# A change to a kernel

A Trainium2 kernel in Tile. Each change is traced through the code before it is run; then its result is given, and at the end why.

## The inputs

From the reference program:

~~~python
D_MODEL = 1024
BATCH = 1
SEQ = 256
DEPTH = 2
N_A_LAYERS = DEPTH // 2
N_B_LAYERS = DEPTH - N_A_LAYERS
EPS = 1e-6
NEG_INF = -1e30
ROPE_THETA = 10000.0
GLA_HEADS = 4
GLA_DK = D_MODEL // (2 * GLA_HEADS)
GLA_DV = D_MODEL // GLA_HEADS
GLA_GATE_RANK = 16
GLA_TAU = 16.0
GLA_CHUNK = 64
GLA_IN = 2 * GLA_HEADS * GLA_DK + 2 * GLA_HEADS * GLA_DV + GLA_GATE_RANK
NSA_HEADS = 16
NSA_KV_HEADS = 4
NSA_GROUP = NSA_HEADS // NSA_KV_HEADS
NSA_HEAD_DIM = D_MODEL // NSA_HEADS
CMP_BLOCK = 32
CMP_STRIDE = 16
CMP_HIDDEN = 4 * NSA_HEAD_DIM
SEL_BLOCK = 64
SEL_TOPK = 16
WINDOW = 512
NSA_QCHUNK = 32
NSA_IN = NSA_HEADS * NSA_HEAD_DIM + 3 * NSA_HEADS
NSA_KV_OUT = 6 * NSA_KV_HEADS * NSA_HEAD_DIM
FORCE_SCORE = 1e4
FFN_DIM = 2816
CONV_WIDTH = 3
gather_blocks = jax.vmap(jax.vmap(lambda blocks, ix: blocks[ix]))
DEPTH_2 = 1
CHUNK = 64
N_META = 16
D_MIX = D_MODEL
M_HEADS = 4
M_HEAD_DIM = (D_MIX // 2) // M_HEADS
M_WIDTH = M_HEADS * M_HEAD_DIM
CONV_W = 4
F_HEADS = 8
def setup_inputs(seed=0):
    out = dict(first_inputs(seed))
    for name, value in second_inputs(seed + 1).items():
        if name != "x":
            out[name + "_2"] = value
    return out
def setup_inputs(seed=0):
    import zlib
    import numpy as np
    out = dict(_drawn_inputs(seed))
    spreads = {}
    factors = {'gla_norm': 3.693,
     'kv_norm': 8.0,
     'cmp_pe_k': 8.0,
     'cmp_pe_v': 6.925,
     'norm_mix_2': 4.118,
     'b_igate_2': 64.0,
     'm_out_norm_2': 21.805,
     'f_q_norm_2': 8.0,
     'f_k_norm_2': 8.0,
     'norm_ffn_2': 22.996}
    for name, (base, spread) in spreads.items():
        noise = np.random.default_rng([zlib.crc32(name.encode()), seed]).standard_normal(out[name].shape)
        drawn = base * np.exp(spread * noise) if base else spread * noise
        out[name] = __import__('jax').numpy.asarray(drawn.astype(out[name].dtype))
    for name, factor in factors.items():
        out[name] = (out[name] * factor).astype(out[name].dtype)
    return out
~~~

## The kernel

This version passes the check below. Parts that the changes do not touch are left out, as marked.

~~~python
from contextlib import ExitStack
import concourse.bass as bass
import concourse.tile as tile
from concourse import mybir
F32 = mybir.dt.float32
F32R = mybir.dt.float32r
BF = mybir.dt.bfloat16
I32 = mybir.dt.int32
U32 = mybir.dt.uint32
AF = mybir.ActivationFunctionType
ALU = mybir.AluOpType
AX = mybir.AxisListType.X
PSUM = bass.MemoryType.PSUM
D = 1024
KT = 8
T = 256
NMETA = 16
L2 = T + NMETA
FF = 2816
NF = FF // 128
EPS = 1e-6
NEG = -1e30
class Pack:
    def __init__(self):
        self.parts, self.at, self.n = [], {}, 0
    def add(self, name, a):
        import numpy as np
        a = np.asarray(a, dtype=np.float32).reshape(128, -1)
        self.at[name] = (self.n, self.n + a.shape[1])
        self.n += a.shape[1]
        self.parts.append(a)
# ... lines 32 to 36 left out
MASKED = (16, 8, 4, 2, 1)
def prep(inp):
# ... lines 39 to 48 left out
        return np.ascontiguousarray(w.reshape(k // 256, 2, 128, f // 512, 512).transpose(3, 0, 2, 1, 4)).reshape(f // 512 * (k // 256), 128, 1024)
    A = {}
# ... lines 51 to 57 stand in the diff
        P0.add(f"conv{l}", cw.reshape(4, 2, NF, 128).transpose(3, 2, 1, 0))
    A["c0"] = P0.array()
    w = g["gla_w_in"][0]
    wa = np.concatenate([w[:, 3072:3088], z((D, 112), w.dtype)], axis=1)
# ... lines 62 to 64 left out
    A["gla_o"] = tunits(g["gla_w_o"][0])
    PG = Pack()
# ... lines 67 to 84 left out
    PN = Pack()
    half = 32
    inv = (np.float32(10000.0) ** (-np.arange(half, dtype=np.float32) / np.float32(half))).astype(np.float32)
    ang = np.arange(T, dtype=np.float32)[None, :] * inv[:, None]
    PN.add("cos", np.tile(np.cos(ang), (4, 1)))
    PN.add("sin", np.tile(np.sin(ang), (4, 1)))
# ... lines 91 to 120 left out
    PM = Pack()
# ... lines 122 to 139 left out
    A["p_v"] = g["peer_v_2"][0].reshape(128, 128, D)
    at = {"c0": P0.at, "cg": PG.at, "cn": PN.at, "cm": PM.at}
    A["x"] = g["x"].reshape(T, D)
    return A, at
# ... lines 144 to 149 stand in the diff
        self.k = 0
        self.bg = []
        self.ctiles = {}
        self.right = None
        self.wp = self.pool("w")
# ... lines 155 to 160 stand in the diff
        self.k += 1
        kw = {}
        if tag:
            kw["tag"] = tag
        if bufs:
            kw["bufs"] = bufs
        return pool.tile(shape, dt, name=f"{tag or 'v'}_{self.k}", **kw)
    def ps(self):
        self.k += 1
        return self.pp.tile([128, 512], F32, name=f"ps_{self.k}", tag="ps")
# ... lines 171 to 175 left out
    def cc(self, what, src="c0"):
        a, b = self.at[src][what]
        return self.ctiles[src][:, a:b]
    def tick(self, n=1):
        for _ in range(n):
            while self.bg:
                try:
                    next(self.bg[0])
                    break
                except StopIteration:
                    self.bg.pop(0)
    def drain(self):
        while self.bg:
            self.tick()
    def unit(self, ap):
        nc = self.nc
        raw = self.t(self.wp, [128, 1024], F32, tag="raw", bufs=self.RAW)
        nc.sync.dma_start(raw, ap)
        hi = self.t(self.wp, [128, 1024], F32R, tag="whi", bufs=self.SPL)
        nc.scalar.activation(hi, raw, AF.Copy)
        lo = self.t(self.wp, [128, 1024], F32R, tag="wlo", bufs=self.SPL)
        nc.vector.tensor_sub(lo, raw, hi.bitcast(F32))
        return hi, lo
    def split(self, hi, lo, src):
        self.nc.scalar.activation(hi, src, AF.Copy)
        self.nc.vector.tensor_sub(lo, src, hi.bitcast(F32))
    def mm3(self, o, lh, ll, rh, rl, first, last):
        nc = self.nc
        nc.tensor.matmul(o, lh, rh, start=first, stop=False)
        nc.tensor.matmul(o, lh, rl, start=False, stop=False)
        nc.tensor.matmul(o, ll, rh, start=False, stop=last)
    def unit_w(self, ap, xh, xl, n, o):
        hi, lo = self.unit(ap)
# ... lines 209 to 221 stand in the diff
        for g in range(units.shape[0] // 4):
            ps = [self.ps() for _ in tt]
            for u in range(4):
                hi, lo = self.unit(units[4 * g + u])
                for j in range(2):
                    k = 2 * u + j
                    s = slice(512 * j, 512 * j + 512)
                    for o, (a, _) in zip(ps, tt):
                        a = slice(a, a + 128)
# ... lines 231 to 236 stand in the diff
        y = self.t(pool, [rows, n], tag=f"ny{n}", bufs=2)
        q = self.t(pool, [rows, n], tag=f"nq{n}", bufs=2)
        nc.vector.tensor_scalar(v, v, scale, EPS, op0=ALU.mult, op1=ALU.add)
        yi, vi = y.bitcast(I32), v.bitcast(I32)
        nc.vector.tensor_scalar(yi, vi, 1, None, op0=ALU.logical_shift_right)
        nc.vector.tensor_scalar(yi, yi, -1, 1597463007, op0=ALU.mult, op1=ALU.add)
        for _ in range(3):
            nc.vector.tensor_mul(q, y, y)
            nc.vector.scalar_tensor_tensor(q, q, -0.5, v, op0=ALU.mult, op1=ALU.mult)
            nc.vector.scalar_tensor_tensor(y, q, 1.5, y, op0=ALU.add, op1=ALU.mult)
        return y
    def open_right(self, gains, extra=()):
        self.right = ExitStack()
        self.rp = self.pool(f"right{self.k}", self.right, "right")
        self.gains = {}
        for g in gains:
            t = self.gains[g] = self.t(self.rp, [128, D])
            i = GAINS.index(g)
            self.nc.scalar.dma_start(t, self.A["gains"][i:i + 1].to_broadcast([128, D]))
    def close_right(self):
        self.right.close()
    def xt(self, pool=None, n=T, tag="xt"):
        return [self.t(pool or self.ap, [128, KT, n], F32R, tag=tag + c, bufs=1) for c in "hl"]
    def turn_half(self, xn, hi, lo, k, at):
        p = self.ps()
        for j in range(4):
            self.nc.tensor.transpose(p[:, j * 128:(j + 1) * 128], xn[:, j * 128:(j + 1) * 128], self.ident)
        src = p.rearrange("p (k t) -> p k t", k=4)
        self.split(hi[:, k:k + 4, at:at + 128], lo[:, k:k + 4, at:at + 128], src)
# ... lines 266 to 357 stand in the diff
        for t in range(2):
            for g in range(2):
# ... lines 360 to 366 stand in the diff
            for g in range(2):
                nrm.stat(t, g)
            nrm.start(t)
            for g in range(2):
                nrm.turn(t, g)
    def gla(self):
        nc = self.nc
        with ExitStack() as es:
# ... lines 375 to 380 left out
            xh, xl = self.xh, self.xl
# ... lines 382 to 390 left out
            levels = (128, 64, 32) + MASKED
            E = {}
            bf = b.rearrange("p h t -> p (h t)")
            kf = qk[:, 0].rearrange("p h t -> p (h t)")
            qf = qk[:, 1].rearrange("p h t -> p (h t)")
            def view(a, m):
                return a.rearrange("p (n u m) -> p n u m", u=2, m=m)
            def decays():
                z = self.t(sp, [128, 4, T])
                mn = self.t(sp, [128, 4, T])
                for h2 in range(2):
                    pz = self.ps()
                    for j in range(2):
# ... lines 404 to 407 left out
                        nc.vector.tensor_scalar(mn[:, h], zs, ba[:, h:h + 1], 0.0, op0=ALU.add, op1=ALU.min)
                nc.scalar.activation(z, z, AF.Exp, scale=-1.0)
                nc.scalar.activation(z, z, AF.Ln, bias=1.0)
                nc.vector.tensor_sub(z, mn, z)
# ... lines 412 to 426 stand in the diff
                    self.bg.append(decays())
                    return
                w, h = divmod(i - 1, 4)
                if w == 0:
                    nc.scalar.activation(qk[:, 0, h], p[:, :T], AF.Copy)
                else:
                    nc.scalar.activation(qk[:, 1, h], p[:, :T], AF.Copy, scale=128.0 ** -0.5)
# ... lines 434 to 436 left out
            self.drain()
# ... lines 438 to 440 left out
            oh, ol = self.xt(sp)
            ss = self.t(sp, [128, 8])
            def products(m):
# ... lines 444 to 464 left out
                else:
                    mask = self.cc(f"m{m}", "cg") if m else self.ident
                    for t in range(2):
                        p = self.ps()
                        for h in range(4):
                            s = slice(t * 128, t * 128 + 128)
                            nc.tensor.matmul(p[:, h * 128:(h + 1) * 128], kk[:, h, s], qq[:, h, s], start=True, stop=True)
                        nc.vector.copy_predicated(att[:, t * 4:t * 4 + 4], mask[:, None, :].bitcast(U32).to_broadcast([128, 4, 128]),
# ... lines 473 to 482 stand in the diff
                    prev = m
                    yield
# ... lines 485 to 487 left out
                for t in range(2):
                    for h2 in range(2):
                        p = po[t, h2] = self.ps()
                        for j in range(2):
# ... lines 492 to 494 left out
                                nc.tensor.matmul(o, attx[:, h], v[:, 0, h * 256:(h + 1) * 256], start=True, stop=False)
                            nc.tensor.matmul(o, att[:, t * 4 + h], v[:, t, h * 256:(h + 1) * 256], start=not t, stop=True)
# ... lines 497 to 503 stand in the diff
                        nc.vector.scalar_tensor_tensor(on[:, t, s], po[t, h // 2][:, (h % 2) * 256:(h % 2 + 1) * 256], r[:, t * 4 + h:t * 4 + h + 1],
                                                       gg[:, s], op0=ALU.mult, op1=ALU.mult)
                    yield
                for t in range(2):
                    nc.vector.tensor_mul(on[:, t, :512], on[:, t, :512], rg[:, t, :512])
                    self.turn_half(on[:, t, :512], oh, ol, 0, t * 128)
                    yield
            def evac_b(g, ps):
                for t in range(2):
                    s = slice((g % 2) * 512, (g % 2) * 512 + 512)
                    if g < 2:
                        nc.scalar.activation(v[:, t, s], ps[t], AF.Copy)
                    else:
                        nc.scalar.activation(rg[:, t, s], ps[t], AF.Silu)
            self.bg.append(attention())
            self.gemm_t(self.A["gla_b"], xh, xl, self.TT, evac_b)
            self.drain()
            for t in range(2):
# ... lines 522 to 529 stand in the diff
            gh = self.t(sp, [128, NF, T], F32R)
            gl = self.t(sp, [128, NF, T], F32R)
            cw = self.cc(f"conv{l}").rearrange("p (f u j) -> p f u j", u=2, j=4)
            def evac(i, p):
                if i == 0:
                    self.close_right()
                    nrm.append(after())
# ... lines 537 to 547 left out
            nrm = []
            self.gemm_w(self.A[f"up{l}"], self.xh, self.xl, T, evac, per=2)
            nrm = nrm[0]()
            ps = [[self.ps() for _ in range(2)] for _ in range(2)]
            def prod(f, t, g):
                hi, lo = un[f]
                s, w = slice(t * 128, t * 128 + 128), slice(512 * g, 512 * g + 512)
                self.mm3(ps[t][g], gh[:, f, s], gl[:, f, s], hi[:, w], lo[:, w], f == 0, f == NF - 1)
            un = {}
# ... lines 557 to 572 left out
            for f in last:
                prod(f, 1, 0)
            self.add_half(nrm, 1, 0, ps[1][0])
            nrm.turn(0, 0)
            prod(last[0], 1, 1)
            prod(last[1], 1, 1)
            nrm.turn(0, 1)
            prod(last[2], 1, 1)
# ... lines 581 to 588 stand in the diff
        return lambda: self.Norm(self, self.x, [("kv", self.kh, self.kl), ("mix1", self.xh, self.xl)])
    def nsa(self):
        nc = self.nc
        cn = lambda n: self.cc(n, "cn")
# ... lines 593 to 602 stand in the diff
            nc.gpsimd.tensor_copy(bid, self.ident)
            xh, xl, kh, kl = self.xh, self.xl, self.kh, self.kl
# ... lines 605 to 609 left out
            kT = self.t(sp, [128, 2, 2, T])
            qT = self.t(sp, [128, 8, T])
            qr = self.t(sp, [128, 8, T])
            vs = self.t(sp, [128, 2, 512])
            gt = self.t(sp, [128, 2, 48])
            pcT = self.t(sp, [128, 2, T])
            oh, ol = self.xt(sp)
            def rope(dst, raw):
                p = self.ps()
                nc.tensor.matmul(p, cn("rot"), raw.rearrange("p j t -> p (j t)"), start=True, stop=True)
                u = self.t(sp, [128, 2, T], tag="rp", bufs=1)
                nc.vector.tensor_mul(u, p.rearrange("p (j t) -> p j t", j=2), cn("sin")[:, None, :].to_broadcast([128, 2, T]))
                nc.gpsimd.tensor_mul(dst, raw, cn("cos")[:, None, :].to_broadcast([128, 2, T]))
                nc.vector.tensor_add(dst, dst, u)
            def rope_later(*a):
# ... lines 625 to 632 stand in the diff
                    nc.tensor.matmul(p, cn(f"dup{e}"), raw.rearrange("p j t -> p (j t)"), start=True, stop=True)
                    src = p.rearrange("p (j b s u) -> p j b s u", j=2, b=16, u=2)
                    for par in range(2):
                        r = slice(64 * par, 64 * par + 64)
                        for i in range(2):
                            nc.vector.tensor_add(xx[i][:, :512].rearrange("p (j e b s) -> p j e b s", j=2, e=2, s=8)[r, :, e],
# ... lines 639 to 658 stand in the diff
                if n == "k":
                    for u in range(2):
                        nc.tensor.matmul(p[:, :64], cn("w2k")[:, u * 128:(u + 1) * 128], gT[:, u], start=u == 0, stop=u == 1)
                    for par in range(2):
                        r = slice(64 * par, 64 * par + 64)
# ... lines 664 to 674 left out
                for j in range(2):
                    nc.vector.tensor_mul(vblk[:, 4 * j:4 * j + 4],
# ... lines 677 to 693 stand in the diff
                a = slice(t * 128, t * 128 + 128)
                for k in range(KT):
                    s = slice(k * 128, k * 128 + 48)
                    self.mm3(p[:, t * 48:(t + 1) * 48], xh[:, k, a], xl[:, k, a], hi[:, s], lo[:, s], k == 0, k == KT - 1)
            gf = gt.rearrange("p t c -> p (t c)")
# ... lines 699 to 705 stand in the diff
                for i in range(2):
                    for g in range(2):
                        f = 2 * i + g
                        nc.tensor.matmul(pc[i][32 * f:32 * f + 32, :T], kc[:, j].rearrange("p u n -> p (u n)"), qT[:, 4 * j + f],
                                         start=True, stop=True, tile_position=(0, 32 * f))
                    a = slice(64 * i, 64 * i + 64)
                    nc.scalar.activation(ct[a], pc[i][a, :T], AF.Copy)
# ... lines 713 to 800 left out
            def heads(a, b):
                for h in range(a, b):
                    scores(h)
                    yield
                    if h >= 2:
                        values(h - 2)
                    if h >= 1:
                        turned(h - 1)
                    yield
                if b == 16:
                    values(14)
                    turned(15)
# ... lines 813 to 831 stand in the diff
        meta = self.t(self.rp, [NMETA, D])
        nc.scalar.dma_start(meta, self.A["meta"])
        def make():
            ss = self.t(self.rp, [NMETA, 1])
            sq = self.t(self.rp, [NMETA, D])
            nc.scalar.activation(sq, meta, AF.Square, accum_out=ss)
            r = self.rstd(self.rp, ss, 1, 1.0 / D)
# ... lines 839 to 845 left out
    def mix2(self):
        nc = self.nc
        cm = lambda n: self.cc(n, "cm")
        with ExitStack() as es:
            sp = self.pool("mix2", es)
            self.consts("cm", sp)
            bcm = self.t(sp, [128, 128], BF)
            bid = self.t(sp, [128, 128], BF)
            nc.gpsimd.tensor_copy(bcm, cm("causal"))
            nc.gpsimd.tensor_copy(bid, self.ident)
            sel = self.t(sp, [128, 12], F32R)
            nc.vector.tensor_copy(sel, cm("sel"))
# ... lines 858 to 864 stand in the diff
            gT = self.t(sp, [128, 3, 128])
            ones = self.t(sp, [128, L2])
            nc.gpsimd.memset(ones, 1.0)
            fkT = self.t(sp, [128, 4, L2])
            fqT = self.t(sp, [128, 4, T])
            fv = self.t(sp, [128, 3, 512])
            mT = self.t(sp, [128, 8, L2])
# ... lines 872 to 874 left out
            yh, yl = self.xt(sp)
            E = [self.t(sp, [128, 4, T]) for _ in range(3)]
# ... lines 877 to 931 left out
            def evac_w(i, p):
                if i == 0:
                    self.bg.append(gates(p))
                    return
                i -= 1
                w = cq[:, i]
                o = self.t(sp, [128, L2], tag="cv", bufs=2)
                s = p[:, :L2]
                nc.scalar.activation(o, s, AF.Copy, scale=w[:, 3:4])
                for j in (2, 1, 0):
                    d = 3 - j
                    nc.vector.scalar_tensor_tensor(o[:, d:], s[:, :L2 - d], w[:, j:j + 1], o[:, d:], op0=ALU.mult, op1=ALU.add)
                nc.scalar.activation(mT[:, i], o, AF.Silu)
# ... lines 945 to 1025 left out
            def foxes():
                for h in range(10):
                    if h < 8:
                        fox(h)
                    if 2 <= h:
                        fox_v(h - 2)
                    if 1 <= h < 9:
                        fox_t(h - 1)
                    yield
            def mlstm():
                dn = self.t(sp, [128, 8])
                ss = self.t(sp, [128, 8])
                e = self.t(sp, [128, 8])
                po = []
                for t in range(2):
                    for h in range(4):
# ... lines 1042 to 1050 left out
                        sq = self.t(sp, [128, 128], tag="msq", bufs=2)
# ... lines 1052 to 1055 left out
                nc.vector.tensor_add(e.rearrange("p (t h) -> p t h", t=2), gT[:, 1:, 32:36], gT[:, 1:, 96:100])
                nc.scalar.activation(e, e, AF.Exp, scale=-1.0)
                nc.vector.scalar_tensor_tensor(dn, dn, -1.0, dn, op0=ALU.mult, op1=ALU.max)
                nc.vector.tensor_max(dn, dn, e)
# ... lines 1060 to 1066 stand in the diff
                        s = so[:, t, h * 128:(h + 1) * 128]
                        nc.vector.scalar_tensor_tensor(s, po[t * 2 + h // 2][:, (h % 2) * 129:(h % 2) * 129 + 128],
                                                       r[:, t * 4 + h:t * 4 + h + 1], s, op0=ALU.mult, op1=ALU.mult)
# ... lines 1070 to 1079 left out
            def evac_fv(g, ps):
                for i in range(3):
                    nc.scalar.activation(fv[:, i], ps[i], AF.Copy)
            def evac_mv(g, ps):
                for i in range(3):
                    nc.scalar.activation(mv[:, i, :, :128], ps[i].rearrange("p (h d) -> p h d", h=4), AF.Copy)
            def evac_mo(g, ps):
                for i in range(2):
# ... lines 1088 to 1107 stand in the diff
        x, xh, xl = self.x, self.xh, self.xl
        with ExitStack() as es:
            hp = self.pool("peerh", es)
            sp = self.pool("peer", es)
            i128 = self.t(sp, [128, 128, NB], BF)
            nc.gpsimd.iota(i128, pattern=[[1, 128], [0, NB]], base=0, channel_multiplier=0, allow_small_or_imprecise_dtypes=True)
            iT = self.t(sp, [128, T], BF)
# ... lines 1115 to 1133 left out
            def v_load(c, bufs=2):
                un = self.unit(self.A["p_v"][c])
# ... lines 1136 to 1142 left out
            def v_chunk(c):
                un, w = v_load(c)
# ... lines 1145 to 1170 left out
            with ExitStack() as es2:
# ... lines 1172 to 1208 left out
                def finish():
# ... lines 1210 to 1255 left out
                    rest = self.t(kp, [128, T], tag="ex", bufs=1)
# ... lines 1257 to 1262 left out
                qT = {}
# ... lines 1264 to 1280 left out
                self.drain()
            hb = self.pool("peerh2", es)
            op = self.pool("onehot", es)
            def phase(fs, half=None):
                n = len(fs)
# ... lines 1286 to 1292 stand in the diff
            phase(U(32, 48), 0)
            phase(V(0, 32))
            H.pop(0)
# ... lines 1296 to 1307 left out
def tile_network(tc, A, at, out):
    with ExitStack() as es:
# ... lines 1310 to 1318 stand in the diff
    import numpy as np
    import concourse.bacc as bacc
    from concourse.bass_utils import run_bass_kernel_spmd
    arrays, at = prep(inputs)
    nc = bacc.Bacc("TRN2", target_bir_lowering=False, num_devices=1)
    arrays = {"in_" + k: np.ascontiguousarray(v) for k, v in arrays.items()}
    A = {k[3:]: nc.dram_tensor(k, v.shape, mybir.dt.from_np(v.dtype), kind="ExternalInput").ap() for k, v in arrays.items()}
# ... lines 1326 to 1330 left out
~~~

## The check

Each version is built for the chip and then run in the instruction-level simulator with its race detector on. The run must end, and the outputs must be finite and agree with the reference within bounds. A version can fail by a data race, a semaphore race, a deadlock, NaN or inf, wrong values, a read of memory that it has not written, or a refusal by the build. The simulator fills memory that was never written with NaN and refuses most reads of bytes that still belong to an earlier tile. Tile gives a tile its slot at its first write; tiles of one tag take their slots in the order in which the code first writes them, while other ready work may be reordered; a deadlock over slots is found when the kernel is built. The race detector takes semaphore waits and drains, with what follows from them, as order. Queue order serves between TensorE's matmuls and transposes, except in the row-tile case below; on another engine it does not order a compute instruction's write after an earlier compute instruction's read, whatever the distance. It also counts as data races, when nothing orders them, two engines on one PSUM bank and 32-partition quadrant, reads included; two matmuls from different row tiles of one tiling mode into one bank and quadrant; and two Pool instructions in which different Q7 cores both read or both write the same 16 partitions, the cores being counted from each operand's start partition. A wait on an engine's compute instruction covers its earlier compute instructions. Most reads of SBUF or PSUM bytes last written under another tensor's name are refused, padding included.

## Change 1, to the kernel above

~~~diff
--- before.py
+++ after.py
@@ -51,7 +51,6 @@
     p = np.arange(128)[:, None]
     c = np.arange(128)[None, :]
     P0 = Pack()
-    P0.add("ident", (p == c))
     P0.add("b_alpha", cols(g["gla_b_alpha"][0]))
     for l in range(2):
         cw = np.stack([g["ffn_conv_w"][l][j] for j in range(3)] + [g["ffn_conv_b"][l]])
@@ -144,6 +143,7 @@
 class Net:
     RAW, SPL = 4, 4
     TT = ((0, 128), (128, 128))
+    TM = ((0, NMETA), (NMETA, 128), (NMETA + 128, 128))
     def __init__(self, tc, A, at, stack):
         self.tc, self.nc, self.A, self.at = tc, tc.nc, A, at
         self.es = stack
@@ -155,6 +155,12 @@
         self.cp = self.pool("c")
         self.ap = self.pool("act")
         self.pp = stack.enter_context(tc.tile_pool(name="ps", bufs=8, space=PSUM))
+        self.ident = self.t(self.cp, [128, 128])
+        self.neg = self.t(self.cp, [128, 8])
+        self.nc.gpsimd.memset(self.ident, 0.0)
+        self.nc.gpsimd.affine_select(self.ident, self.ident, pattern=[[-1, 128]], compare_op=ALU.not_equal, fill=1.0, base=0,
+                                     channel_multiplier=1)
+        self.nc.gpsimd.memset(self.neg, -0.5)
     def pool(self, name, stack=None, side=None):
         return (stack or self.es).enter_context(self.tc.tile_pool(name=name, bufs=1, side=side, reuse_waits="tile"))
     def t(self, pool, shape, dt=F32, tag=None, bufs=None):
@@ -209,13 +215,13 @@
         for k in range(KT):
             s = slice(k * 128, (k + 1) * 128)
             self.mm3(o, hi[:, s], lo[:, s], xh[:, k, :n], xl[:, k, :n], k == 0, k == KT - 1)
-    def gemm_w(self, units, xh, xl, n, evac, per=1):
+    def gemm_w(self, units, xh, xl, n, evac, per=1, ticks=1):
         p = None
         for i in range(units.shape[0]):
             if i % per == 0:
                 p = self.ps()
             self.unit_w(units[i], xh, xl, n, p[:, (i % per) * n:(i % per) * n + n])
-            self.tick()
+            self.tick(ticks)
             if i % per == per - 1:
                 evac(i // per, p)
     def gemm_t(self, units, xh, xl, tt, evac):
@@ -231,6 +237,11 @@
                         self.mm3(o, xh[:, k, a], xl[:, k, a], hi[:, s], lo[:, s], k == 0, k == KT - 1)
                 self.tick()
             evac(g, ps)
+    def root(self, pool, v, n, scale):
+        r = self.t(pool, [128, n])
+        self.nc.gpsimd.tensor_scalar(r, v, scale, EPS, op0=ALU.mult, op1=ALU.add)
+        self.nc.gpsimd.tensor_tensor(r, r, self.neg[:, :n], op=ALU.pow)
+        return r
     def rstd(self, pool, v, n, scale):
         nc = self.nc
         rows = v.shape[0]
@@ -266,92 +277,130 @@
     class Norm:
         def __init__(self, net, x, dests, at=0):
             self.n, self.x, self.dests, self.at = net, x, dests, at
+            self.src = x
             self.ss = net.t(net.rp, [128, 4])
             self.xn = {}
         def half(self, t, g):
             return self.x[:, t, g * 512:(g + 1) * 512]
-        def square(self, ss, t, g):
-            sq = self.n.t(self.n.rp, [128, 512], BF, tag="sq", bufs=2)
-            self.n.nc.scalar.activation(sq, self.half(t, g), AF.Square, accum_out=ss[:, 2 * t + g:2 * t + g + 1])
+        def square(self, ss, t, g, x):
+            sq = self.n.t(self.n.rp, [128, 512], BF, tag="sq", bufs=1)
+            self.n.nc.vector.scalar_tensor_tensor(sq, x, 1.0 / D, x, op0=ALU.mult, op1=ALU.mult, accum_out=ss[:, 2 * t + g:2 * t + g + 1])
         def stat(self, t, g):
-            self.square(self.ss, t, g)
-        def rms(self, ss, t):
+            self.square(self.ss, t, g, self.half(t, g))
+        def pow(self, v):
+            r = self.n.t(self.n.rp, [128, 1], tag="nr", bufs=4)
+            self.n.nc.gpsimd.tensor_tensor(r, v, self.n.neg[:, 0:1], op=ALU.pow)
+            return r
+        def root(self, t):
             v = self.n.t(self.n.rp, [128, 1], tag="nv", bufs=4)
-            self.n.nc.vector.tensor_add(v, ss[:, 2 * t:2 * t + 1], ss[:, 2 * t + 1:2 * t + 2])
-            return v
-        def root(self, t):
-            return self.n.rstd(self.n.rp, self.rms(self.ss, t), 1, 1.0 / D)
+            self.n.nc.gpsimd.tensor_scalar(v, self.ss[:, 2 * t:2 * t + 1], self.ss[:, 2 * t + 1:2 * t + 2], EPS, op0=ALU.add, op1=ALU.add)
+            return self.pow(v)
+        def scale(self, t, i):
+            for g in range(2):
+                c = slice(g * 512, (g + 1) * 512)
+                xn = self.xn[t, g, i] = self.n.t(self.n.rp, [128, 512], tag="xn", bufs=3)
+                self.n.nc.vector.scalar_tensor_tensor(xn, self.src[:, t, c], self.rs[t], self.n.gains[self.dests[i][0]][:, c],
+                                                      op0=ALU.mult, op1=ALU.mult)
+        rs = {}
         def start(self, t):
-            r = self.root(t)
-            for g in range(2):
-                for i, (gain, _, _) in enumerate(self.dests):
-                    xn = self.xn[t, g, i] = self.n.t(self.n.rp, [128, 512], tag="xn", bufs=4)
-                    self.n.nc.vector.scalar_tensor_tensor(xn, self.half(t, g), r, self.n.gains[gain][:, g * 512:(g + 1) * 512],
-                                                          op0=ALU.mult, op1=ALU.mult)
-        def turn(self, t, g):
-            for i, (_, hi, lo) in enumerate(self.dests):
-                self.n.turn_half(self.xn[t, g, i], hi, lo, 4 * g, self.at + t * 128)
+            self.rs = {**self.rs, t: self.root(t)}
+            self.scale(t, 0)
+        def turn(self, t, g, i=0):
+            _, hi, lo = self.dests[i]
+            self.n.turn_half(self.xn[t, g, i], hi, lo, 4 * g, self.at + t * 128)
+        def second(self):
+            for t in range(2):
+                self.scale(t, 1)
+                yield
+                for g in range(2):
+                    self.turn(t, g, 1)
+                    yield
     class Norm2(Norm):
         def __init__(self, net, x, dests, at):
             super().__init__(net, x, dests, at)
             self.s2 = net.t(net.rp, [128, 4])
+            self.src = net.t(net.rp, [128, 2, D])
+        def square(self, ss, t, g, x):
+            sq = self.n.t(self.n.rp, [128, 512], BF, tag="sq", bufs=1)
+            self.n.nc.scalar.activation(sq, x, AF.Square, scale=1.0 / 32.0, accum_out=ss[:, 2 * t + g:2 * t + g + 1])
         def stat(self, t, g):
-            self.square(self.ss, t, g)
-            h = self.half(t, g)
-            self.n.nc.vector.tensor_mul(h, h, self.n.gains["fin"][:, g * 512:(g + 1) * 512])
-            self.square(self.s2, t, g)
+            c = slice(g * 512, (g + 1) * 512)
+            self.n.nc.vector.tensor_mul(self.src[:, t, c], self.half(t, g), self.n.gains["fin"][:, c])
+            self.square(self.ss, t, g, self.half(t, g))
+            self.square(self.s2, t, g, self.src[:, t, c])
         def root(self, t):
             nc = self.n.nc
-            r = super().root(t)
-            v = self.rms(self.s2, t)
-            nc.vector.tensor_mul(v, v, r)
-            nc.vector.tensor_mul(v, v, r)
-            r2 = self.n.rstd(self.n.rp, v, 1, 1.0 / D)
-            nc.vector.tensor_mul(r2, r2, r)
-            self.r = r
+            r = self.r = super().root(t)
+            v = self.n.t(self.n.rp, [128, 1], tag="nv", bufs=4)
+            nc.gpsimd.tensor_scalar(v, self.s2[:, 2 * t:2 * t + 1], self.s2[:, 2 * t + 1:2 * t + 2], r, op0=ALU.add, op1=ALU.mult)
+            nc.gpsimd.tensor_scalar(v, v, r, EPS, op0=ALU.mult, op1=ALU.add)
+            r2 = self.pow(v)
+            nc.gpsimd.tensor_mul(r2, r2, r)
             return r2
         def start(self, t):
             super().start(t)
-            self.n.nc.scalar.activation(self.x[:, t], self.x[:, t], AF.Copy, scale=self.r)
+            self.n.nc.scalar.activation(self.x[:, t], self.src[:, t], AF.Copy, scale=self.r)
     def add_half(self, nrm, t, g, p):
         h = nrm.half(t, g)
         self.nc.vector.tensor_add(h, p, h)
         nrm.stat(t, g)
-    def residual(self, units, xh, xl, nrm):
-        ps = [self.ps() for _ in range(2)]
-        for u in range(4):
-            hi, lo = self.unit(units[u])
-            for j in range(2):
-                k, s = 2 * u + j, slice(512 * j, 512 * j + 512)
-                for t in range(2):
-                    a = slice(t * 128, t * 128 + 128)
-                    self.mm3(ps[t], xh[:, k, a], xl[:, k, a], hi[:, s], lo[:, s], k == 0, k == KT - 1)
-            self.tick()
-        for t in range(2):
-            self.add_half(nrm, t, 0, ps[t])
-        ps = [self.ps() for _ in range(2)]
-        un = []
-        def prod(t, u):
-            hi, lo = un[u]
+    class Residual:
+        def __init__(self, net, units, xh, xl):
+            self.n, self.units, self.xh, self.xl = net, units, xh, xl
+            self.ps = None
+            self.done = 0
+        def prod(self, ps, t, u, un):
+            hi, lo = un
             for j in range(2):
                 k, s = 2 * u + j, slice(512 * j, 512 * j + 512)
                 a = slice(t * 128, t * 128 + 128)
-                self.mm3(ps[t], xh[:, k, a], xl[:, k, a], hi[:, s], lo[:, s], k == 0, k == KT - 1)
-        for u in range(4):
-            un.append(self.unit(units[4 + u]))
-            prod(0, u)
-        self.add_half(nrm, 0, 1, ps[0])
-        nrm.start(0)
-        prod(1, 0)
-        prod(1, 1)
-        nrm.turn(0, 0)
-        prod(1, 2)
-        nrm.turn(0, 1)
-        prod(1, 3)
-        self.add_half(nrm, 1, 1, ps[1])
-        nrm.start(1)
-        nrm.turn(1, 0)
-        nrm.turn(1, 1)
+                self.n.mm3(ps[t], self.xh[:, k, a], self.xl[:, k, a], hi[:, s], lo[:, s], k == 0, k == KT - 1)
+        def step(self):
+            if not self.ps:
+                self.ps = [self.n.ps() for _ in range(2)]
+            un = self.n.unit(self.units[self.done])
+            for t in range(2):
+                self.prod(self.ps, t, self.done, un)
+            self.done += 1
+        def finish(self, nrm, fill=None):
+            n = self.n
+            while self.done < 4:
+                self.step()
+                n.tick()
+            for t in range(2):
+                n.add_half(nrm, t, 0, self.ps[t])
+            ps = [n.ps() for _ in range(2)]
+            un = []
+            for u in range(4):
+                un.append(n.unit(self.units[4 + u]))
+                self.prod(ps, 0, u, un[u])
+            n.add_half(nrm, 0, 1, ps[0])
+            nrm.start(0)
+            self.prod(ps, 1, 0, un[0])
+            self.prod(ps, 1, 1, un[1])
+            nrm.turn(0, 0)
+            self.prod(ps, 1, 2, un[2])
+            nrm.turn(0, 1)
+            self.prod(ps, 1, 3, un[3])
+            n.add_half(nrm, 1, 1, ps[1])
+            nrm.start(1)
+            nrm.turn(1, 0)
+            nrm.turn(1, 1)
+    def lead(self, units, xh, xl, tt):
+        un = [self.unit(units[u]) for u in range(4)]
+        ps = [self.ps() for _ in tt]
+        def prod(i):
+            a = slice(tt[i][0], tt[i][0] + 128)
+            for u in range(4):
+                for j in range(2):
+                    k, s = 2 * u + j, slice(512 * j, 512 * j + 512)
+                    self.mm3(ps[i], xh[:, k, a], xl[:, k, a], un[u][0][:, s], un[u][1][:, s], k == 0, k == KT - 1)
+        for i in range(len(tt) - 1):
+            prod(i)
+        def rest():
+            prod(len(tt) - 1)
+            return ps
+        return rest
     def begin(self):
         nc = self.nc
         x = self.x = self.t(self.ap, [128, 2, D])
@@ -360,7 +409,6 @@
                 nc.sync.dma_start(x[:, t, g * 512:(g + 1) * 512], self.A["x"][t * 128:(t + 1) * 128, g * 512:(g + 1) * 512])
         self.open_right(["mix0"])
         self.consts("c0", self.cp)
-        self.ident = self.cc("ident")
         self.xh, self.xl = self.xt(n=L2)
         nrm = self.Norm(self, x, [("mix0", self.xh, self.xl)])
         for t in range(2):
@@ -412,15 +460,17 @@
                 for h in range(4):
                     nc.vector.tensor_tensor_scan(b[:, h], ones, z[:, h], 0.0, op0=ALU.mult, op1=ALU.add)
                 yield
-                for m in levels:
-                    n = 512 // m
-                    e = E[m] = self.t(sp, [128, 1024])
-                    ev, bv = view(e, m), view(bf, m)
-                    r = bv[:, :, 0, m - 1:m].to_broadcast([128, n, m])
-                    nc.vector.tensor_sub(ev[:, :, 0], r, bv[:, :, 0])
-                    nc.vector.tensor_sub(ev[:, :, 1], bv[:, :, 1], r)
-                    nc.scalar.activation(e, e, AF.Exp, scale=1.0 / 16.0)
-                    yield
+                for m in levels[:4]:
+                    decay(m)
+                    yield
+            def decay(m):
+                n = 512 // m
+                e = E[m] = self.t(sp, [128, 1024])
+                ev, bv = view(e, m), view(bf, m)
+                r = bv[:, :, 0, m - 1:m].to_broadcast([128, n, m])
+                nc.vector.tensor_sub(ev[:, :, 0], r, bv[:, :, 0])
+                nc.vector.tensor_sub(ev[:, :, 1], bv[:, :, 1], r)
+                nc.scalar.activation(e, e, AF.Exp, scale=1.0 / 16.0)
             def evac_a(i, p):
                 if i == 0:
                     nc.vector.tensor_copy(aT, p[:16, :T])
@@ -473,10 +523,12 @@
                                                   p.rearrange("p (h t) -> p h t", h=4))
             def attention():
                 prev = None
-                for m in levels + (0,):
+                for i, m in enumerate(levels + (0,)):
+                    if i + 4 < len(levels):
+                        decay(levels[i + 4])
                     if m:
                         ev = view(E[m], m)
-                        nc.vector.tensor_mul(ev[:, :, 0], ev[:, :, 0], view(kf, m)[:, :, 0])
+                        nc.gpsimd.tensor_mul(ev[:, :, 0], ev[:, :, 0], view(kf, m)[:, :, 0])
                         nc.gpsimd.tensor_mul(ev[:, :, 1], ev[:, :, 1], view(qf, m)[:, :, 1])
                     if prev is not None:
                         products(prev)
@@ -497,7 +549,7 @@
                             sq = self.t(sp, [128, 256], tag="sq", bufs=2)
                             nc.scalar.activation(sq, o, AF.Square, accum_out=ss[:, t * 4 + h:t * 4 + h + 1])
                     yield
-                r = self.rstd(sp, ss, 8, 1.0 / 256)
+                r = self.root(sp, ss, 8, 1.0 / 256)
                 for t in range(2):
                     for h in range(4):
                         s = slice(h * 256, (h + 1) * 256)
@@ -522,8 +574,8 @@
                 nc.vector.tensor_mul(on[:, t, 512:], on[:, t, 512:], rg[:, t, 512:])
                 self.turn_half(on[:, t, 512:], oh, ol, 4, t * 128)
             nrm = self.Norm(self, self.x, [("ffn0", self.xh, self.xl)])
-            self.residual(self.A["gla_o"], oh, ol, nrm)
-    def ffn(self, l, after):
+            self.Residual(self, self.A["gla_o"], oh, ol).finish(nrm)
+    def ffn(self, l, after, lead):
         nc = self.nc
         with ExitStack() as es:
             sp = self.pool(f"ffn{l}", es)
@@ -581,8 +633,10 @@
             prod(last[3], 1, 1)
             self.add_half(nrm, 1, 1, ps[1][1])
             nrm.start(1)
+            self.rest = lead()
             nrm.turn(1, 0)
             nrm.turn(1, 1)
+            self.nrm = nrm
     def before_nsa(self):
         self.open_right(["kv", "mix1"])
         self.kh, self.kl = self.xt(self.rp, tag="kt")
@@ -593,10 +647,13 @@
         with ExitStack() as es:
             sp = self.pool("nsa", es)
             self.consts("cn", sp)
-            w1 = {}
-            for n in "kv":
-                w1[n] = self.t(sp, [128, 16, 256], tag="w1", bufs=1)
-                nc.scalar.dma_start(w1[n], self.A[f"cw1{n}"])
+            w1 = []
+            def load_w1(n, i):
+                w = self.t(sp, [128, 4, 256], tag="w1", bufs=4)
+                nc.sync.dma_start(w, self.A[f"cw1{n}"][:, 4 * i:4 * i + 4])
+                w1.append(w)
+            for i in range(4):
+                load_w1("k", i)
             bcm = self.t(sp, [128, 128], BF)
             bid = self.t(sp, [128, 128], BF)
             nc.gpsimd.tensor_copy(bcm, cn("causal"))
@@ -625,8 +682,10 @@
                 yield
                 rope(*a)
                 yield
-            def compress(n, raw):
-                xx = [self.t(sp, [128, 520], tag=f"cx{i}", bufs=1) for i in range(2)]
+            xs = {}
+            def spread(n, raw):
+                yield
+                xx = xs[n] = [self.t(sp, [128, 520]) for i in range(2)]
                 nc.gpsimd.memset(xx[1][:, 512:], 0.0)
                 for e in range(2):
                     p = self.ps()
@@ -639,20 +698,25 @@
                                                  src[r, :, :, :, par],
                                                  cn(f"pe{n}")[r, 8 * i:8 * i + 8][:, None, None, :].to_broadcast([64, 2, 16, 8]))
                 yield
+            def compress(n):
+                xx = xs[n]
                 ph = self.ps()
                 for jj in range(16):
                     i = jj // 8
-                    nc.tensor.matmul(ph[:64, :256], xx[i].rearrange("p (n s) -> p n s", s=8)[:, i:i + 64, jj % 8], w1[n][:, jj],
+                    nc.tensor.matmul(ph[:64, :256], xx[i].rearrange("p (n s) -> p n s", s=8)[:, i:i + 64, jj % 8], w1[0][:, jj % 4],
                                      start=jj == 0, stop=jj == 15)
-                    if jj == 7:
+                    if jj % 4 == 3:
+                        w1.pop(0)
+                        if n == "k":
+                            load_w1("v", jj // 4)
                         yield
-                ge = self.t(sp, [64, 256], tag="ge", bufs=2)
+                ge = self.t(sp, [64, 256], tag="ge", bufs=1)
                 nc.scalar.activation(ge, ph[:64, :256], AF.Gelu_apprx_tanh)
                 yield
                 p = self.ps()
                 for u in range(2):
                     nc.tensor.transpose(p[:, u * 64:u * 64 + 64], ge[:, u * 128:(u + 1) * 128], self.ident[:64, :64])
-                gT = self.t(sp, [128, 2, 64], tag="geT", bufs=2)
+                gT = self.t(sp, [128, 2, 64], tag="geT", bufs=1)
                 nc.vector.tensor_copy(gT.rearrange("p u n -> p (u n)"), p[:, :128])
                 yield
                 p = self.ps()
@@ -677,17 +741,21 @@
                                          p[:, j * 128:(j + 1) * 128].rearrange("p (u d) -> p u d", u=2)[:, None].to_broadcast([128, 4, 2, 64]),
                                          cn("blk").rearrange("p (g u) -> p g u", u=2)[:, :, :, None].to_broadcast([128, 4, 2, 64]))
                 yield
+            later = []
             def evac_kv(i, p):
                 raw = self.t(sp, [128, 2, T], tag="kraw", bufs=2)
                 nc.scalar.activation(raw.rearrange("p j t -> p (j t)"), p, AF.Copy)
-                self.bg.append(compress("kv"[i], raw) if i < 2 else rope_later(kT[:, i - 2], raw))
-            self.gemm_w(self.A["kv_a"], kh, kl, T, evac_kv, per=2)
-            def evac_v(g, ps):
-                for t in range(2):
-                    nc.scalar.activation(vs[:, t], ps[t], AF.Copy)
-            self.gemm_t(self.A["kv_b"], kh, kl, self.TT, evac_v)
-            self.close_right()
-            self.open_right(["ffn1"])
+                self.bg.insert(0, spread("kv"[i], raw) if i < 2 else rope_later(kT[:, i - 2], raw))
+                if i < 2:
+                    self.bg.append(compress("kv"[i]))
+            ps = self.rest()
+            for t in range(2):
+                nc.scalar.activation(vs[:, t], ps[t], AF.Copy)
+            sec = self.nrm.second()
+            self.bg.append(sec)
+            self.gemm_w(self.A["kv_a"], kh, kl, T, evac_kv, per=2, ticks=2)
+            for _ in sec:
+                pass
             hi, lo = self.unit(self.A["nsa_q"][0])
             p = self.ps()
             for t in range(2):
@@ -699,7 +767,6 @@
             nc.scalar.activation(gf, p[:, :96], AF.Exp, scale=-1.0)
             nc.vector.tensor_scalar(gf, gf, 1.0, None, op0=ALU.add)
             nc.vector.reciprocal(gf, gf)
-            self.tick()
             def comp(j):
                 pc = [self.ps() for _ in range(2)]
                 ct = self.t(sp, [128, T], tag="ct", bufs=1)
@@ -813,19 +880,63 @@
                     yield
                     values(15)
                     yield
-            def evac_q(i, p):
-                q = qT[:, 2 * i:2 * i + 2]
-                nc.scalar.activation(q.rearrange("p j t -> p (j t)"), p, AF.Copy, scale=0.125)
-                self.bg.append(rope_later(qr[:, 2 * i:2 * i + 2], q))
-                if i == 1:
-                    self.bg.append(comp(0))
-                    self.bg.append(heads(0, 8))
-            self.gemm_w(self.A["nsa_q"][1:], xh, xl, T, evac_q, per=2)
-            self.bg.insert(1, comp(1))
-            self.bg.append(heads(8, 16))
+            qu = self.A["nsa_q"][1:]
+            qp = {}
+            def query(f):
+                i, j = divmod(f, 2)
+                if j == 0:
+                    qp[i] = self.ps()
+                self.unit_w(qu[f], xh, xl, T, qp[i][:, j * T:(j + 1) * T])
+                if j:
+                    q = qT[:, 2 * i:2 * i + 2]
+                    nc.scalar.activation(q.rearrange("p j t -> p (j t)"), qp.pop(i), AF.Copy, scale=0.125)
+            def ropes(i):
+                rope(qr[:, 2 * i:2 * i + 2], qT[:, 2 * i:2 * i + 2])
+            for f in range(4):
+                query(f)
+                self.tick()
+                if f == 2:
+                    ropes(0)
+            res = self.Residual(self, self.A["nsa_o"], oh, ol)
             self.drain()
+            self.close_right()
+            self.open_right(["ffn1"])
+            hg = heads(0, 16)
+            c0, c1 = comp(0), comp(1)
+            step = lambda g: next(g, None)
+            query(4)
+            ropes(1)
+            step(c0)
+            step(hg)
+            query(5)
+            step(c0)
+            step(hg)
+            step(hg)
+            query(6)
+            ropes(2)
+            step(c0)
+            step(hg)
+            query(7)
+            step(c0)
+            step(c1)
+            step(hg)
+            step(hg)
+            ropes(3)
+            step(c1)
+            for i in range(3):
+                step(hg)
+                step(hg)
+                if i < 2:
+                    step(c1)
+            for h in range(6, 16):
+                step(hg)
+                if h in (8, 11, 14):
+                    res.step()
+                step(hg)
+            for _ in hg:
+                pass
             nrm = self.Norm(self, self.x, [("ffn1", self.xh, self.xl)])
-            self.residual(self.A["nsa_o"], oh, ol, nrm)
+            res.finish(nrm)
     def before_mix2(self):
         nc = self.nc
         self.open_right(["fin", "mix2"])
@@ -858,7 +969,7 @@
             gqk = self.t(sp, [128, 1])
             nc.vector.scalar_tensor_tensor(gqk, cm("g_q"), 0.125, cm("g_k"), op0=ALU.mult, op1=ALU.mult)
             xh, xl = self.xh, self.xl
-            TM = ((0, NMETA), (NMETA, 128), (NMETA + 128, 128))
+            TM = self.TM
             G = self.t(sp, [128, L2])
             Gh = self.t(sp, [128, L2], F32R)
             Gl = self.t(sp, [128, L2], F32R)
@@ -1060,7 +1171,7 @@
                 nc.vector.reciprocal(dn, dn)
                 nc.vector.tensor_mul(ss, ss, dn)
                 nc.vector.tensor_mul(ss, ss, dn)
-                r = self.rstd(sp, ss, 8, 1.0 / 128)
+                r = self.root(sp, ss, 8, 1.0 / 128)
                 nc.vector.tensor_mul(r, r, dn)
                 for t in range(2):
                     for h in range(4):
@@ -1088,20 +1199,28 @@
                     nc.scalar.activation(so[:, i], ps[i], AF.Exp, scale=-1.0)
                     nc.vector.tensor_scalar(so[:, i], so[:, i], 1.0, None, op0=ALU.add)
                     nc.vector.reciprocal(so[:, i], so[:, i])
-            self.gemm_w(self.A["m_w"], xh, xl, L2, evac_w)
-            self.bg.append(weights())
-            self.gemm_t(self.A["m_t"][0:4], xh, xl, TM, lambda g, ps: self.bg.insert(0, head_norm(ps, TM, fkT, None)))
-            self.gemm_t(self.A["m_t"][4:8], xh, xl, TM[1:], lambda g, ps: self.bg.insert(0, head_norm(ps, TM[1:], fqT, gqk)))
+            bg = self.bg
+            bg.append(head_norm(self.rest(), TM, fkT, None))
+            self.gemm_w(self.A["m_w"][0:1], xh, xl, L2, evac_w)
+            self.gemm_t(self.A["m_t"][4:8], xh, xl, TM[1:], lambda g, ps: bg.append(head_norm(ps, TM[1:], fqT, gqk)))
+            self.gemm_w(self.A["m_w"][1:], xh, xl, L2, lambda i, p: evac_w(i + 1, p))
+            self.gemm_t(self.A["m_t"][16:20], xh, xl, TM[1:], evac_mo)
+            bg.append(weights())
+            self.gemm_t(self.A["m_t"][12:16], xh, xl, TM, evac_mv)
+            self.drain()
+            bg.append(mlstm())
             self.gemm_t(self.A["m_t"][8:12], xh, xl, TM, evac_fv)
-            self.bg.append(foxes())
-            self.gemm_t(self.A["m_t"][12:16], xh, xl, TM, evac_mv)
-            self.gemm_t(self.A["m_t"][16:20], xh, xl, TM[1:], evac_mo)
             self.close_right()
             self.open_right(["ffn2"])
-            self.bg.append(mlstm())
+            res = self.Residual(self, self.A["m_o"], yh, yl)
+            fx = foxes()
+            for i, _ in enumerate(fx):
+                self.tick()
+                if i in (2, 5, 7, 9):
+                    res.step()
             self.drain()
             nrm = self.Norm(self, self.x, [("ffn2", self.xh, self.xl)])
-            self.residual(self.A["m_o"], yh, yl, nrm)
+            res.finish(nrm)
     def peer(self, out):
         nc = self.nc
         NB = 16
@@ -1286,7 +1405,7 @@
                 bb = list(range(T // NB)) if half is not None else []
                 for i, f in enumerate(fs):
                     f()
-                    while bb and len(bb) > (T // NB) * (n - 1 - i) / n:
+                    while bb and len(bb) > (T // NB) * (n - 3 - i) / (n - 2):
                         gates_batch(half, bb.pop(0), op)
             U = lambda a, b: [lambda c=c: u_pair(c) for c in range(a, b)]
             V = lambda a, b: [lambda c=c: v_chunk(c) for c in range(a, b)]
@@ -1310,9 +1429,9 @@
         n = Net(tc, A, at, es)
         n.begin()
         n.gla()
-        n.ffn(0, n.before_nsa)
+        n.ffn(0, n.before_nsa, lambda: n.lead(A["kv_b"], n.kh, n.kl, n.TT))
         n.nsa()
-        n.ffn(1, n.before_mix2)
+        n.ffn(1, n.before_mix2, lambda: n.lead(A["m_t"], n.xh, n.xl, n.TM))
         n.mix2()
         n.peer(out)
 def kernel(**inputs):
~~~

### Trace

**Step 1. The hunks in order.**
- prep: "ident" leaves pack c0. `Net` gains `TM`, `ident` [128,128] and `neg` [128,8], written by Pool.
- `gemm_w` gains `ticks`. A new `root` works on Pool with `ALU.pow`.
- `Norm`: VectorE square with accumulator, Pool root, `xn` bufs 4→3, `sq` 2→1, dests split by `second`. `Norm2` gains `src` [128,2,1024] and ACT squares at scale 1/32.
- `residual` becomes class `Residual` (`step`, `finish`). `lead` is new.
- gla: four `E` levels are computed later, and one product moves to Pool.
- ffn: `self.rest = lead()` before the last turns.
- nsa: `w1` in 4 quarter tiles, `spread` split from `compress`, hand-ordered queries, `comp`, heads and `res.step`.
- mix2: reordered gemms, `mlstm` before `foxes`, early `res.step`. peer: batch pacing.

**Step 2. Is `ident` right and written first?** Pool memsets 0, then `affine_select` keeps the input where p - j != 0 and fills 1.0 on the diagonal. Both are emitted in `__init__`, before `begin`. `mask[:, None, :].bitcast(U32)` sees 0 or 0x3f800000, as before. `b_alpha` and `conv` are found by name through `P0.at`, so removing columns shifts nothing.

**Step 3. Norm arithmetic.** VectorE gives the sum of x*x/1024 per half, and Pool adds both halves and EPS, then raises to `neg` = -0.5. That is the old root. In `Norm2`, (x/32)^2 = x*x/1024. v = (s2a+s2b)*r, then v*r+EPS, pow, times r: the old r2. `scale` multiplies `src` (x*fin) by r2, and x becomes src*r. Every Pool operand is in SBUF and starts at partition 0, so the Q7 cores line up. Whether the VectorE accumulator adds rests on the instruction's usual meaning. The Trainium skill does not say which ALU ops Pool offers.

**Step 4. Slots in the norm.** `nr` bufs=4: Norm2 makes r and r2 for t=0 and 1, four tiles. `nv`: four as well. `xn` bufs=3: `start(0)` writes two, and `turn(0,0)` and `turn(0,1)` read them before `start(1)` writes the next two. The third and fourth wait only for turns already emitted. `second` writes two per t and turns both before the next t.

**Step 5. `lead`: columns, banks, weight slots.** It stands after `turn(0,0)` and `turn(0,1)`. With TT, `prod(0)` reads kh columns 0:128, turned. With TM (at=16), `prod(0)` reads 0:128 and `prod(1)` 16:144: t=0 fills 16:144 and the meta rows fill 0:16 (the writing lines are left out; `make` runs earlier). The last tile, 128:256 or 144:272, is read in `rest()`, after `turn(1,*)`. The four units fill all SPL=4 slots until `rest()`. Does a `unit` call intervene? In nsa the printed lines have none before `ps = self.rest()`, since the w1 loads use their own tag. In mix2, the printed setup has none either. The last PSUM tile takes its bank at its first write, in `rest`, so it holds nothing meanwhile.

**Step 6. gla levels.** `decays` makes 128, 64, 32, 16. Attention trip 0 makes 8, trip 1 makes 4, trip 2 makes 2, trip 3 makes 1. Trip 4 reads E[8], and trip 7 reads E[1]. No level is read early.

**Step 7. nsa background work.** `kraw` has two slots. After unit 1, bg = [spread k, sec, compress k]. Unit 2's two ticks emit spread k's body. Evac 1 follows unit 3, and unit 4's ticks emit spread v. Evac 2 (after unit 5) takes slot 0, already read; unit 6 emits that rope, and evac 3 takes slot 1, already read by spread v. The bodies therefore precede each reuse.

`w1`: compress k reads `w1[0]` for jj 0..3, pops it, loads v quarter 0 into the freed slot, and so on to jj=15. Then the list holds v's four quarters. compress v stands behind compress k in bg, so it starts with v quarter 0. The v DMAs on the sync queue wait for matmuls already emitted. `ge` and `geT` at bufs=1 fit that order.

`sec` is exhausted by `for _ in sec` before `nsa_q` reads xh; bg later meets StopIteration and pops it. `close_right` follows `self.drain()`, after the last kh, gain and xn reads.

**Step 8. nsa queries and heads.** Queries 0..3 write qT 0..3, needed by `comp(0)`; c1 starts after query(7), with qT 4..7 written. ropes(0) at f=2 follows query(1); ropes(1), (2), (3) follow queries 3, 5, 7. In the loop, `res.step` at h=8 reads k 0,1 (four heads) when values are emitted to 5; at h=11 k 2,3 with values to 8; at h=14 k 4,5, heads 8..11, with values to 11, exactly enough. k 6,7 wait for `finish`. The bodies of `scores`, `values` and the tail of `comp` are left out, so whether four steps finish c0 before its results are read stays unseen.

**Step 9. mix2.** `m_w[0:1]` reaches evac_w with i=0 (gates) and the rest with i+1: the old indices. Held banks: fk 3, gates 1, fq 2, plus one gemm and one temporary make 8, the pool size, if nothing has drained. `weights` comes after all mT evacs and is drained before `mlstm`. `fv` precedes `foxes`.

`res.step` at i=2 reads yh k 0,1; at 5, k 2,3; at 7, k 4,5; at 9, k 6,7. `fox_t(7)` is emitted at i=8, and `fox_t(3)` at i=4. If fox fills k 4..7, steps 2 and 3 are covered. Steps 0 and 1 need mlstm's turns: mlstm has had 4+3 = 7 ticks by i=2. Its yields and turns are in lines left out, so this remains a risk. Its accumulators `po[t * 2 + h // 2]` take 4 banks, plus 3 of the fv gemm = 7 of 8.

**Step 10. Space and peer.** The nsa pool gains 4160 bytes for xs and loses 1024+512; right loses 2048+1024. Mix2's right gains 8192 for src and loses 3072; its total cannot be formed. In `phase`, n=16 empties bb by i=13, with a divisor of 14; with half None, bb is empty and the quotient is not evaluated.

**Step 11. Weighing.** No printed line shows a fault. The riskiest new access is the first mix2 `res.step` reading yh k 0,1, which would be a read of unwritten memory if mlstm were not finished; `self.tick()` before it gives the seventh step, and the spacing (2, 5, 7, 9) matches the fox turns. For nsa, the emitted `values(11)` closes the tightest step under a plain head order. A pass is the likelier outcome.

Verdict before the run: it passes the check (chance of passing: 69 in 100).

### Result

The version passed the check.

## Why change 1 passed

A near version deadlocked:

~~~text
DeadlockException: Deadlock detected!
Tile cx1_623_3947 (needed by I-3948, InstMemset from kernel.py::687) is waiting for a slot of tag 'cx1' of pool 'nsa' (bufs=1); all of that tag's slots are held by cx1_590_3707.
Tile w1_602_3815 (needed by I-3816, InstDMACopy from kernel.py::653) is waiting for a slot of tag 'w1' of pool 'nsa' (bufs=4); all of that tag's slots are held by w1_528_3355, w1_529_3357, w1_530_3359, w1_531_3361.
Tile kraw_576_3629 (needed by I-3630, InstActivation from kernel.py::743) is waiting for a slot of tag 'kraw' of pool 'nsa' (bufs=2); all of that tag's slots are held by kraw_555_3478, kraw_566_3552.
[cut]
~~~

From that version to this one (the hunks that bear on the fault; 6 others are left out):

~~~diff
--- before.py
+++ after.py
@@ -216,5 +216,5 @@
             s = slice(k * 128, (k + 1) * 128)
             self.mm3(o, hi[:, s], lo[:, s], xh[:, k, :n], xl[:, k, :n], k == 0, k == KT - 1)
-    def gemm_w(self, units, xh, xl, n, evac, per=1):
+    def gemm_w(self, units, xh, xl, n, evac, per=1, ticks=1):
         p = None
         for i in range(units.shape[0]):
@@ -222,5 +222,5 @@
                 p = self.ps()
             self.unit_w(units[i], xh, xl, n, p[:, (i % per) * n:(i % per) * n + n])
-            self.tick()
+            self.tick(ticks)
             if i % per == per - 1:
                 evac(i // per, p)
@@ -683,6 +683,8 @@
                 rope(*a)
                 yield
-            def compress(n, raw):
-                xx = [self.t(sp, [128, 520], tag=f"cx{i}", bufs=1) for i in range(2)]
+            xs = {}
+            def spread(n, raw):
+                yield
+                xx = xs[n] = [self.t(sp, [128, 520]) for i in range(2)]
                 nc.gpsimd.memset(xx[1][:, 512:], 0.0)
                 for e in range(2):
@@ -697,4 +699,6 @@
                                                  cn(f"pe{n}")[r, 8 * i:8 * i + 8][:, None, None, :].to_broadcast([64, 2, 16, 8]))
                 yield
+            def compress(n):
+                xx = xs[n]
                 ph = self.ps()
                 for jj in range(16):
@@ -742,15 +746,15 @@
                 raw = self.t(sp, [128, 2, T], tag="kraw", bufs=2)
                 nc.scalar.activation(raw.rearrange("p j t -> p (j t)"), p, AF.Copy)
+                self.bg.insert(0, spread("kv"[i], raw) if i < 2 else rope_later(kT[:, i - 2], raw))
                 if i < 2:
-                    self.bg.append(compress("kv"[i], raw))
-                else:
-                    self.bg.insert(0, rope_later(kT[:, i - 2], raw))
+                    self.bg.append(compress("kv"[i]))
             ps = self.rest()
             for t in range(2):
                 nc.scalar.activation(vs[:, t], ps[t], AF.Copy)
-            self.bg.append(self.nrm.second())
-            self.gemm_w(self.A["kv_a"], kh, kl, T, evac_kv, per=2)
-            while self.bg and len(self.bg) > 2:
-                self.tick()
+            sec = self.nrm.second()
+            self.bg.append(sec)
+            self.gemm_w(self.A["kv_a"], kh, kl, T, evac_kv, per=2, ticks=2)
+            for _ in sec:
+                pass
             hi, lo = self.unit(self.A["nsa_q"][0])
             p = self.ps()
~~~

The easiest place to break is the two-slot `kraw` tag in `evac_kv`. Its third write reuses the first slot, and its `rope_later` goes to the front of `bg`, ahead of any reader still queued there, so the reader of the "k" raw must be emitted before that write.

Here `self.bg.insert(0, spread("kv"[i], raw) ...)` puts that reader ahead of `sec`, and `ticks=2` gets past its leading `yield`. The "k" reader is emitted in unit 2 and the "v" reader in unit 4. The third raw is written after unit 5 and the fourth after unit 7.

In the near version `compress(n, raw)`, which held those reads, was appended behind `self.nrm.second()`, with one tick a unit. `second` has six yields, so units 0 to 5 spent every tick on it. The third evacuation then came before any read of the first raw. This matches `kraw_576` waiting on `kraw_555` and `kraw_566`.

Its rope, inserted at the front, takes a PSUM tile ahead of the readers' tiles, which likely closes the circle. The `w1` wait (all four slots held) and the `cx1` wait fit the stalled `compress`. The new untagged `xx` tiles also remove the `cx1` sharing. The rule comes from the message and the checker's description: a tag's tiles take slots in code order, and a tile waits while all of that tag's slots are held. In the earlier passing kernel, `compress` was queued with no `second` ahead of it.

On a chip. No chip run of this version is shown, and a pass in the simulator leaves that open.

The trace in hindsight. The forecast was right. Step 7 decided it: spread k in unit 2 and spread v in unit 4, before evac 2 and evac 3 reuse their slots.

Step 7 is false in "`sec` is exhausted by `for _ in sec`" and "bg later meets StopIteration and pops it". With `bg` empty at the start, `sec` gets four ticks in units 0 and 1 and its last two in unit 3, then is popped in unit 5, where compress k begins. The `for` loop finds nothing left; the conclusion about xh stands.

The pass settles for the checker the doubts about Pool's `pow`, the `comp` steps, and the first mix2 `res.step`. Steps 5, 8 and 9 leaned on left-out lines, and step 3 on the accumulator's usual meaning.

To carry over. When evacuations refill a small tag while background generators read it, count the ticks and the yields queued ahead, and check that each slot's reader is emitted before the write that reuses the slot.
